# A change to a kernel

A Trainium2 kernel in raw Bass. Each change is traced through the code before it is run; then its result is given, and at the end why.

## The inputs

From the reference program:

~~~python
D_MODEL = 1024
BATCH = 1
SEQ = 512
DEPTH = 2
A_HEADS = 4
A_DK = 128
A_DV = 128
A_KD = A_HEADS * A_DK
A_WIDTH = A_HEADS * A_DV
A_CHUNK = 64
B_Q_HEADS = 8
B_KV_HEADS = 2
B_HEAD_DIM = 64
B_WIDTH = B_Q_HEADS * B_HEAD_DIM
B_KV_WIDTH = B_KV_HEADS * B_HEAD_DIM
WINDOW = 128
ROPE_DIM = B_HEAD_DIM // 4
ROPE_THETA = 500000.0
AB_IN_WIDTH = 2 * A_KD + 2 * A_WIDTH + B_WIDTH + 2 * B_KV_WIDTH
AB_OUT_WIDTH = A_WIDTH + B_WIDTH
POOL_WINDOWS = (2, 4, 8, 16)
POOL_GROUPS = 4
POOL_GROUP = D_MODEL // POOL_GROUPS
D_FF = 2816
CONV_WIDTH = 3
N_EVEN = (DEPTH + 1) // 2
N_ODD = DEPTH // 2
ALPHA = (2.0 * DEPTH) ** 0.25
BETA = (8.0 * DEPTH) ** -0.25
LN_EPS = 1e-5
RMS_EPS = 1e-6
F32 = jnp.float32
CTX_LEN = 256
GRID_W = 64
N_EVEN_2 = (DEPTH + 1) // 2
N_ODD_2 = DEPTH // 2
N_MOD = 6
EPS = 1e-6
MIX_WIDTH = D_MODEL
FOURIER_WIDTH = MIX_WIDTH // 2
FOURIER_GROUPS = 4
FOURIER_GROUP_DIM = FOURIER_WIDTH // FOURIER_GROUPS
GLA_HEADS = 4
GLA_DV = GLA_VAL_WIDTH // GLA_HEADS
def setup_inputs(seed=0):
    out = dict(first_inputs(seed))
    for name, value in second_inputs(seed + 1).items():
        if name != "x":
            out[name + "_2"] = value
    return out
def setup_inputs(seed=0):
    import zlib
    import numpy as np
    out = dict(_drawn_inputs(seed))
    spreads = {}
    factors = {'hgrn_norm_g': 8.0,
     'attn_sinks': 8.0,
     'pool_scale': 8.0,
     'ffn_conv_b': 8.0,
     'g_norm_mix_2': 3.739,
     'g_norm_ffn_2': 3.175,
     'g_norm_final_2': 2.723,
     'g_gla_out_2': 7.183,
     'g_q_2': 8.0,
     'g_k_2': 8.0,
     'b_ffn_conv_2': 3.739}
    for name, (base, spread) in spreads.items():
        noise = np.random.default_rng([zlib.crc32(name.encode()), seed]).standard_normal(out[name].shape)
        drawn = base * np.exp(spread * noise) if base else spread * noise
        out[name] = __import__('jax').numpy.asarray(drawn.astype(out[name].dtype))
    for name, factor in factors.items():
        out[name] = (out[name] * factor).astype(out[name].dtype)
    return out
~~~

## The kernel

This version passes the check below. Parts that the changes do not touch are left out, as marked.

~~~python
from contextlib import ExitStack, contextmanager
import numpy as np
import concourse.bass as bass
from concourse import mybir
F32 = mybir.dt.float32
F32R = mybir.dt.float32r
I32 = mybir.dt.int32
U8 = mybir.dt.uint8
ALU = mybir.AluOpType
ACT = mybir.ActivationFunctionType
AX = mybir.AxisListType
P = 128
D = 1024
KD = D // P
CTX, LAT = 256, 512
TALL = CTX + LAT
CHUNK = 128
# ... lines 18 to 21 left out
NMOD = 6 * KD
JW = 192
JOBS = 6 * D // JW
START_JOBS = -(-2 * D // JW)
# ... lines 26 to 37 left out
class Ticket:
    def __init__(self, counter, value, loop):
        self.counter, self.value, self.loop = counter, value, loop
class Counter:
    def __init__(self, name, sem):
        self.name, self.sem, self.value = name, sem, 0
# ... lines 44 to 46 left out
class Program:
# ... lines 48 to 53 left out
    def wait(self, engine, *tickets):
        due = []
        for t in tickets:
            if t is None:
                continue
            value = t.value
            if t.loop is not None and t.loop.closed:
                value += (t.loop.count - 1) * t.loop.strides.get(t.counter.name, 0)
            inside = t.loop is not None and not t.loop.closed
            key = (engine, t.counter.name, inside)
            if self.waited.get(key, -1) >= value:
                continue
            self.waited[key] = value
            if inside:
                value = self.engines[engine].snap(value + t.loop.index * t.loop.strides.get(t.counter.name, 0))
            due.append((t.counter.sem, value))
        for sem, value in due:
            self.engines[engine].wait_ge(sem, value)
    def previous(self, t):
        return Ticket(t.counter, t.value - t.loop.strides[t.counter.name], t.loop)
    def done(self, name, instruction, step=1):
        c = self.counters[name]
        instruction.then_inc(c.sem, step)
        c.value += step
        return Ticket(c, c.value, self.loop)
    def at(self, name):
        return Ticket(self.counters[name], self.counters[name].value, self.loop)
    def pe(self, instruction):
        return self.done("pe", instruction)
    def act(self, instruction):
        return self.done("act", instruction)
    def dve(self, instruction):
        return self.done("dve", instruction)
    def pool(self, instruction):
        return self.done("pool", instruction)
    @contextmanager
    def repeat(self, count, **strides):
        start = {k: c.value for k, c in self.counters.items()}
        self.waited = {}
        with self.nc.Fori(0, count) as i:
            loop = self.loop = Loop(i, count, strides)
            yield i
        made = {k: c.value - start[k] for k, c in self.counters.items() if c.value != start[k]}
        assert made == strides, f"a pass of this loop adds {made}"
        loop.closed, self.loop, self.waited = True, None, {}
        for k, n in strides.items():
            self.counters[k].value += (count - 1) * n
class Kernel:
    def __init__(self, nc, ctx, ins, out):
        self.nc, self.ins, self.out = nc, ins, out
        self.p = Program(nc, ctx)
# ... lines 105 to 110 stand in the diff
        self.free_hl = [None, None]
        self.free_ps = [[], []]
        sb = lambda name, shape, dt=F32: ctx.enter_context(nc.sbuf_tensor(name, shape, dt))
        self.x = sb("x", [P, KD, TALL])
        self.h_hi = sb("h_hi", [P, KD, TALL], F32R)
        self.h_lo = sb("h_lo", [P, KD, TALL], F32R)
        self.w_raw = [sb(f"w_raw{i}", [P, FG * P]) for i in range(2)]
        self.w_hi = [sb(f"w_hi{i}", [P, FG * P], F32R) for i in range(2)]
        self.w_lo = [sb(f"w_lo{i}", [P, FG * P], F32R) for i in range(2)]
        self.ones = sb("ones", [P, P])
        self.ident = sb("ident", [P, P])
        self.mods1 = sb("mods1", [P, 2, NMOD])
        self.mods2 = sb("mods2", [P, 2, NMOD, 2])
        self.small = sb("small", [P, SMALL_COLS])
        self.mean = sb("mean", [P, LAT])
        self.rstd = sb("rstd", [P, TALL])
        self.coef = sb("coef", [P, 4, 2, KD])
        self.c_act = sb("c_act", [P, 3 * KD])
        self.rows = nc.dram_tensor("mod_rows", (4, 2, 6 * D), F32, kind="Internal").ap()
        self.modulations_done = []
        self.columns_read = None
        self.tmp = [sb(f"tmp{i}", [P, LAT]) for i in range(2)]
        self.ps = ctx.enter_context(nc.psum_tensor("ps", [P, 8, BANK], F32))
        self.x_done = self.h_done = self.coef_read = self.bank_free = self.mods_made = self.rstd_free = None
        self.h_plain = [None] * KD
        self.x_tile, self.tmp_free = [None] * KD, [[], []]
    def col(self, name, i=0, n=1):
        at = SMALL[name][0] + i
        return self.small[:, at:at + n]
    def fetch_tile(self, s, name, n, kt):
# ... lines 141 to 147 left out
    def split_tile(self, s, kt):
        p, nc = self.p, self.nc
        raw, hi, lo = (t[s][:, 0:kt * P] for t in (self.w_raw, self.w_hi, self.w_lo))
        p.wait("act", self.loaded[s], self.free_hl[s])
        high = p.act(nc.scalar.activation(hi, raw, ACT.Copy))
        p.wait("dve", high)
        self.low[s] = self.free_w[s] = p.dve(nc.vector.tensor_tensor(lo, raw, hi.bitcast(F32), ALU.subtract))
# ... lines 155 to 190 left out
    both = [(0, CTX, 0), (CTX, LAT, 1)]
    return both if tokens == TALL else both[1:]
class Stream:
    def __init__(self, k, name, first, count, hi, lo, tokens, ready=None):
        self.k, self.name, self.first, self.count, self.kt = k, name, first, count, ORDER[k.tile][2]
        self.hi, self.lo, self.tokens = hi, lo, tokens
        self.ready = list(k.h_ready[:self.kt]) if ready is None else ready
        self.kept = {}
        self.jobs = self.made = None
        assert ORDER[k.tile][:2] == (name, first) and ORDER[k.tile + count - 1][:2] == (name, first + count - 1)
    def host(self, jobs):
        self.jobs = jobs
        jobs.start(self.k.tile % 2)
        return self
    def hosted(self, n, back):
        return not isinstance(n, int) or 0 <= n - back < self.jobs.count
    def product(self, s, low, ps):
        k, p, nc = self.k, self.k.p, self.k.nc
        p.wait("pe", low, *k.free_ps[s])
        wh = k.w_hi[s][:, 0:self.kt * P].rearrange("p (k n) -> p k n", n=P)
        wl = k.w_lo[s][:, 0:self.kt * P].rearrange("p (k n) -> p k n", n=P)
        for c in range(self.kt):
            if self.ready:
                p.wait("pe", self.ready[c])
            for n, (a, b) in enumerate(((wh, self.hi), (wh, self.lo), (wl, self.hi))):
# ... lines 216 to 223 left out
    def step(self, n, s, consume):
        k = self.k
        ps = k.ps[:, 2 * s:2 * s + 2, :]
        product = self.product(s, k.low[s], ps)
# ... lines 228 to 236 left out
        if self.jobs is not None:
            if self.hosted(n, 2):
                self.jobs.store(n - 2, s)
            if self.hosted(n, 1):
                self.jobs.reduce(1 - s)
        k.add_sums()
        if self.made is not None:
            self.take(n - 1, 1 - s, consume)
        if self.jobs is not None and self.hosted(n, 0):
            self.jobs.compute(n, s)
        self.made = product
    def take(self, n, s, consume):
        self.k.free_ps[s] = list(consume(n, s, self.k.ps[:, 2 * s:2 * s + 2, :], self.made))
    def run(self, consume, **strides):
# ... lines 251 to 253 left out
        if self.jobs is not None:
            nv = len(self.jobs.vectors)
# ... lines 256 to 265 left out
        if self.jobs is not None:
            passes = min(passes, (self.jobs.count - peeled) // 2)
        if passes < 2:
            tiles(range(count))
        else:
            tiles(range(peeled))
            with p.repeat(passes, **total) as i:
                carry = lambda t: t and Ticket(t.counter, t.value, p.loop)
# ... lines 274 to 276 left out
                k.low = [carry(t) for t in k.low]
                k.loaded = [carry(t) for t in k.loaded]
                self.kept = {name: carry(t) for name, t in self.kept.items()}
                self.made = carry(self.made)
                if self.jobs is not None:
                    self.jobs.kept = {name: carry(t) for name, t in self.jobs.kept.items()}
                    self.jobs.made = carry(self.jobs.made)
# ... lines 284 to 288 left out
        if self.jobs is not None:
            for n in range(count, self.jobs.count + 2):
                slot = (s0 + n) % 2
                self.jobs.store(n - 2, slot)
                if self.hosted(n, 1):
                    self.jobs.reduce(1 - slot)
            k.modulations_done = self.jobs.read_all()
class Sums:
    def __init__(self, k, tokens, square):
        self.k, self.tokens, self.square, self.count = k, tokens, square, 0
    def add(self, f, written):
        k, p, nc = self.k, self.k.p, self.k.nc
        first, stop = self.count == 0, self.count == KD - 1
        if first:
            p.wait("pe", k.ones_set, k.bank_free, k.columns_read)
        self.count += 1
        for t0, tn, bank in segments(self.tokens):
            value = k.x[:, f, t0:t0 + tn]
            i = k.next_tmp()
            if self.square:
                p.wait("act", written, *k.tmp_free[i])
                squared = p.act(nc.scalar.activation(k.tmp[i][:, 0:tn], value, ACT.Square))
                p.wait("pe", squared)
                value = k.tmp[i][:, 0:tn]
            else:
                p.wait("pe", written)
            self.done = p.pe(nc.tensor.matmul(k.ps[:, 6 + (bank if self.tokens == TALL else 0), 0:tn], k.ones[:, :],
                                              value, start=first, stop=stop))
            if self.square:
                k.tmp_free[i] = [self.done]
# ... lines 319 to 326 left out
class Modulations:
    def __init__(self, space, block, layer, first, count, vectors):
# ... lines 329 to 331 left out
        self.raw, self.part, self.term, self.made = space.raw, space.part, space.term, None
        self.acc, self.row = ([t[:, 0:nv, :] for t in ts] for ts in (space.acc, space.row))
        self.kept = {"stored0": k.p.at("r0"), "stored1": k.p.at("r1")}
        self.after = list(k.modulations_done)
    def fetch(self, j, s, *after):
# ... lines 337 to 344 left out
        self.kept[f"loaded{s}"] = p.done(f"m{s}", k.nc.sync.dma_start(
# ... lines 346 to 349 left out
    def compute(self, j, s):
        k, p, nc = self.k, self.k.p, self.k.nc
        static = isinstance(j, int)
        ready = [self.kept[f"loaded{s}"], self.kept.get(f"reduced{s}"), k.c_done if static else None]
        c = lambda v, kk: k.c_act[:, v * KD + kk:v * KD + kk + 1]
        made = [None] * len(self.vectors)
# ... lines 356 to 370 left out
        parts, made = made[-1], [None] * len(self.vectors)
# ... lines 372 to 384 left out
        self.made = made[-1]
        if not static or j + 2 < self.count:
            self.fetch(j + 2, s, self.made)
    def reduce(self, s):
        k, p, nc = self.k, self.k.p, self.k.nc
        p.wait("pe", self.made, self.kept.get(f"taken{s}"), k.ones_set)
# ... lines 391 to 393 left out
        self.kept[f"reduced{s}"] = p.pe(last)
    def store(self, j, s):
        k, p, nc = self.k, self.k.p, self.k.nc
        p.wait("act", self.kept[f"reduced{s}"], self.kept[f"stored{s}"])
        n = len(self.vectors) * JW
        row = self.row[s][:, :, :].rearrange("p v n -> p (v n)")
        read = self.kept[f"taken{s}"] = p.act(nc.scalar.activation(row, k.ps[0:1, 4 + s, 0:n], ACT.Copy))
# ... lines 401 to 407 left out
        self.kept[f"stored{s}"] = p.done(
            f"r{s}", nc.sync.dma_start(out.unsqueeze(0), self.row[s][:, :, :]), 16)
        self.stores = [self.kept["stored0"], self.kept["stored1"]]
    def read_all(self):
        return [self.made, *self.stores]
class Stages(Kernel):
# ... lines 414 to 421 left out
    def condition_start(self):
# ... lines 423 to 425 left out
        with ExitStack() as ctx:
            jobs = Modulations(Space(self, ctx, "start"), 0, 0, 0, START_JOBS, [0])
            jobs.start(0)
            for n in range(jobs.count):
                jobs.compute(n, n % 2)
                jobs.reduce(n % 2)
                jobs.store(n, n % 2)
            self.modulations_done = jobs.read_all()
        self.columns_of(0, 0, [0], 0, 2 * KD)
    def rotary_table(self, i):
# ... lines 436 to 442 left out
        p.wait("dve", self.angles, self.rstd_free, *self.tmp_free[i])
        made = p.dve(nc.vector.tensor_scalar(turns, ang, float(1.0 / TWO_PI), quarter, ALU.mult, ALU.add))
        p.wait("dve", made)
        made = p.dve(nc.vector.tensor_scalar(turns, turns, 12582912.0, -12582912.0, ALU.add, ALU.add))
# ... lines 447 to 452 left out
        made = p.dve(nc.vector.tensor_scalar(dst, dst, quarter * TWO_PI, 3.1415925, ALU.add, ALU.min))
# ... lines 454 to 457 left out
    def columns_of(self, block, layer, vectors, f0, f1):
        p, nc = self.p, self.nc
        n, nv = f1 - f0, len(vectors)
        mods = self.mods1 if block == 0 else self.mods2
        turn = self.rstd[0:NMOD, 0:2 * P].rearrange("f (v c) -> f v c", v=2)
        rows = self.rows[block * 2 + layer, :, :].rearrange("v (f c) -> v f c", c=P)
        for v in range(nv):
            p.wait("sp", *self.modulations_done, self.rstd_free)
            loaded = p.done("turn", nc.sync.dma_start(turn[0:n, v, :], rows[ROW_OF[vectors[v]], f0:f1, :]), 16)
        p.wait("pe", loaded, self.columns_read)
        for v in range(nv):
            last = nc.tensor.matmul(self.ps[:, 7, v * n:(v + 1) * n], turn[0:n, v, :], self.ident[0:n, 0:n],
                                    is_transpose=True, start=True, stop=True)
        self.rstd_free = turned = p.pe(last)
        p.wait("dve", turned, self.consts)
        bias = self.col("ada_b" if block == 0 else "mod_b", layer * NMOD + f0, n)
        for v in range(nv):
            out = mods[:, layer, f0:f1] if block == 0 else mods[:, layer, f0:f1, SEG_OF[vectors[v]]]
            made = p.dve(nc.vector.tensor_tensor(out, self.ps[:, 7, v * n:(v + 1) * n], bias, ALU.add))
        self.columns_read = self.mods_made = made
        p.wait("dve", made)
        for m in (KD, 4 * KD):
            if f0 <= m < f1:
                for v in range(nv):
                    out = mods[:, layer, m:m + KD] if block == 0 else mods[:, layer, m:m + KD, SEG_OF[vectors[v]]]
                    self.mods_made = p.dve(nc.vector.tensor_scalar(out, out, 1.0, None, ALU.add))
    def mod(self, block, layer, m, f, seg=1):
        at = m * KD + f if isinstance(f, int) else f + m * KD
        at = slice(at, at + 1) if isinstance(at, int) else bass.ds(at, 1)
        if block == 0:
            return self.mods1[:, layer, at]
        return self.mods2[:, layer, at, seg]
    def split(self, f, t0, tn, value, made):
        p, nc = self.p, self.nc
        hi, lo = self.h_hi[:, f, t0:t0 + tn], self.h_lo[:, f, t0:t0 + tn]
        p.wait("act", made)
        high = p.act(nc.scalar.activation(hi, value, ACT.Copy))
# ... lines 495 to 500 stand in the diff
            p, nc = self.p, self.nc
            p.wait("dve", product, x_ready if isinstance(n, int) else None)
            for t0, tn, bank in segments(tokens):
                g = self.mod(block, layer, m, n, seg=bank) if gate is None else gate(n)
                x = self.x[:, n if isinstance(n, int) else bass.ds(n, 1), t0:t0 + tn]
                if not isinstance(n, int):
                    x = x.rearrange("p o t -> p (o t)")
                done = p.dve(nc.vector.scalar_tensor_tensor(x, ps[:, bank, 0:tn], g, x, ALU.mult, ALU.add))
            self.x_done = done
            if self.sums is not None:
                self.due.append((n, done))
            return (done,)
        return consume
    def reciprocal_root(self, r, total, width, eps, made):
        p, nc = self.p, self.nc
        p.wait("act", made, self.rstd_free)
        log = self.bank_free = p.act(nc.scalar.activation(r, total, ACT.Ln, scale=1.0 / width, bias=self.col(EPS_COL[eps])))
        p.wait("act", log)
        return p.act(nc.scalar.activation(r, r, ACT.Exp, scale=-0.5))
    def coefficients(self, block, layer, m, which, seg):
        p, nc = self.p, self.nc
        scale, shift = (self.mods1[:, layer, i * KD:(i + 1) * KD] if block == 0 else
                        self.mods2[:, layer, i * KD:(i + 1) * KD, seg] for i in (m + 1, m))
        g, b, ga, ba = (self.coef[:, i, seg, :] for i in range(4))
        p.wait("dve", self.mods_made, self.consts, self.coef_read)
        if block == 1:
            made = p.dve(nc.vector.tensor_tensor(g, scale, self.col(which, layer * KD, KD), ALU.mult))
            p.dve(nc.vector.tensor_copy(b, shift))
            return p.at("dve")
        made = p.dve(nc.vector.tensor_tensor(b, scale, self.col("ln_b", which * KD, KD), ALU.mult))
        p.dve(nc.vector.tensor_tensor(g, scale, self.col("ln_g", which * KD, KD), ALU.mult))
        p.dve(nc.vector.tensor_scalar(ga, self.col("ln_g", which * KD, KD), ALPHA, None, ALU.mult))
        p.dve(nc.vector.tensor_scalar(ba, self.col("ln_b", which * KD, KD), ALPHA, None, ALU.mult))
        p.wait("dve", made)
        return p.dve(nc.vector.tensor_tensor(b, b, shift, ALU.add))
    def modulated(self, f, t0, tn, xr, seg, made, plain=None):
        p, nc = self.p, self.nc
        g, b = self.coef[:, 0, seg, f:f + 1], self.coef[:, 1, seg, f:f + 1]
        i = self.next_tmp()
        h = self.tmp[i][:, 0:tn] if plain is None else plain[:, f, :]
# ... lines 541 to 548 stand in the diff
    def layer_norm(self, which, layer=None, m=None, plain=None):
        p, nc = self.p, self.nc
        t0, tn = CTX, LAT
        mean, r = self.mean[:, :], self.rstd[:, t0:t0 + tn]
        ready = self.coefficients(0, layer, m, which, 1) if m is not None else None
        self.add_sums()
        p.wait("act", self.sums.done)
        made = self.bank_free = p.act(nc.scalar.activation(mean, self.ps[:, 6, 0:tn], ACT.Copy, scale=1.0 / D))
        self.sums = Sums(self, LAT, True)
        for f in range(KD):
            x = self.x[:, f, t0:t0 + tn]
            p.wait("dve", made)
            self.x_tile[f] = p.dve(nc.vector.tensor_tensor(x, x, mean, ALU.subtract))
            self.sums.add(f, self.x_tile[f])
        rstd = self.reciprocal_root(r, self.ps[:, 6, 0:tn], D, LN_EPS, self.sums.done)
        self.sums = None
        p.wait("dve", rstd, ready)
        if m is not None:
            p.wait("pool", ready)
        for f in range(KD):
            x = self.x[:, f, t0:t0 + tn]
            xr = p.dve(nc.vector.tensor_tensor(x, x, r, ALU.mult))
            if m is None:
                p.wait("dve", xr)
                self.x_tile[f] = p.dve(nc.vector.tensor_scalar(x, x, self.col("ln_g", which * KD + f),
                                                               self.col("ln_b", which * KD + f), ALU.mult, ALU.add))
            else:
                value = self.modulated(f, t0, tn, x, 1, xr, plain)
# ... lines 577 to 582 stand in the diff
        p, nc = self.p, self.nc
        g, b = self.coef[:, 0, 1, :], self.coef[:, 1, 1, :]
        p.wait("dve", self.mods_made)
        p.dve(nc.vector.tensor_copy(g, self.mods1[:, 0, KD:2 * KD]))
        ready = p.dve(nc.vector.tensor_copy(b, self.mods1[:, 0, 0:KD]))
        for f in range(KD):
            x = self.x[:, f, LATS]
# ... lines 590 to 595 stand in the diff
        for _, _, bank in segments(tokens):
            ready = self.coefficients(1, layer, m, gain, bank)
        self.add_sums()
        roots = {}
        for t0, tn, bank in segments(tokens):
            roots[bank] = self.reciprocal_root(self.rstd[:, t0:t0 + tn], self.ps[:, 6 + (bank if tokens == TALL else 0), 0:tn],
                                               D, EPS, self.sums.done)
        self.sums = None
        for f in range(KD):
            for t0, tn, bank in segments(tokens):
                x = self.x[:, f, t0:t0 + tn]
                i = self.next_tmp()
                xr = self.tmp[i][:, 0:tn]
                p.wait("dve", roots[bank], ready, *self.tmp_free[i])
                scaled = p.dve(nc.vector.tensor_tensor(xr, x, self.rstd[:, t0:t0 + tn], ALU.mult))
# ... lines 611 to 618 stand in the diff
        with ExitStack() as ctx:
            sb = lambda name, shape, dt=F32: ctx.enter_context(nc.sbuf_tensor(f"{name}_{block}{layer}", shape, dt))
            t_first = TALL - tokens
            g_hi, g_lo = sb("g_hi", [P, FG, tokens], F32R), sb("g_lo", [P, FG, tokens], F32R)
            conv = [sb("conv_u", [P, TALL]), sb("conv_v", [P, TALL])]
            act = sb("silu_u", [P, TALL])
            g = sb("gated", [P, TALL])
            self.job_space = Space(self, ctx, f"{block}{layer}") if hosting else None
            cw, cb, parts = ("fcw", "fcb", 1) if block == 0 else ("cw2", "cb2", 2)
            base_w, base_b = SMALL[cw][0], SMALL[cb][0]
            down_done = self.h_done
            for half in range(2):
                up = Stream(self, f"up{block}{layer}", half * 2 * FG, 2 * FG, self.h_hi, self.h_lo, tokens)
                if hosting:
                    up.host(hosting.pop(0)(self.job_space))
                def taps(j, part, tap):
                    width = parts * 3 * FT
                    at = base_w + layer * width + (part * 3 + tap) * FT + half * FG
                    return self.small[:, at + j:at + j + 1] if isinstance(j, int) else self.small[:, bass.ds(j + at, 1)]
                def bias(j, part):
                    at = base_b + layer * parts * FT + part * FT + half * FG
                    return self.small[:, at + j:at + j + 1] if isinstance(j, int) else self.small[:, bass.ds(j + at, 1)]
                def convolve(j, part, ps, product, kept):
                    out = conv[part]
                    shifts = ((2, 0), (1, 1), (0, 2)) if block == 0 else ((1, 0), (0, 1), (-1, 2))
                    p.wait("act", product, kept)
                    for t0, tn, bank in segments(tokens):
                        centre = next(tap for d, tap in shifts if d == 0)
                        first = p.act(nc.scalar.activation(out[:, t0:t0 + tn], ps[:, bank, 0:tn], ACT.Identity,
                                                           scale=taps(j, part, centre), bias=bias(j, part)))
                    last = first
                    for d, tap in shifts:
# ... lines 651 to 653 left out
                        for t0, tn, bank in segments(tokens):
                            lo, hi = max(d, 0), tn + min(d, 0)
                            o = out[:, t0 + lo:t0 + hi]
                            last = p.dve(nc.vector.scalar_tensor_tensor(o, ps[:, bank, lo - d:hi - d], taps(j, part, tap),
# ... lines 658 to 660 left out
                def consume(n, s, ps, product):
# ... lines 662 to 665 left out
                    if is_u:
                        made = convolve(j, 0, ps, product, up.kept.get("silu"))
                        p.wait("act", made, up.kept.get("gated"))
                        up.kept["silu"] = p.act(nc.scalar.activation(act[:, tall], conv[0][:, tall], ACT.Silu))
                        return (made,)
                    where = j if isinstance(j, int) else bass.ds(j, 1)
                    hi, lo = g_hi[:, where, :], g_lo[:, where, :]
                    if not isinstance(j, int):
                        hi, lo = hi.rearrange("p o t -> p (o t)"), lo.rearrange("p o t -> p (o t)")
                    if block == 1:
                        made = convolve(j, 1, ps, product, up.kept.get("gated"))
                        p.wait("dve", made, up.kept["silu"], up.kept.get("low"))
                        gated = p.dve(nc.vector.tensor_tensor(g[:, tall], act[:, tall], conv[1][:, tall], ALU.mult))
                        read = made
                    else:
                        p.wait("dve", product, up.kept["silu"], up.kept.get("low"))
                        read = gated = p.dve(nc.vector.tensor_tensor(g[:, tall], act[:, tall], ps[:, 1, 0:LAT], ALU.mult))
                    up.kept["gated"] = gated
                    p.wait("act", gated, down_done)
                    high = p.act(nc.scalar.activation(hi, g[:, tall], ACT.Copy))
                    p.wait("dve", high)
                    low = up.kept["low"] = p.dve(nc.vector.tensor_tensor(lo, g[:, tall], hi.bitcast(F32), ALU.subtract))
                    self.g_ready = [*self.g_ready[1:], low]
# ... lines 689 to 712 left out
    def keep(self, dst, tokens, scale=1.0, func=ACT.Copy):
        t_first = TALL - tokens
        def consume(n, s, ps, product):
            p, nc = self.p, self.nc
            p.wait("act", product, self.z_free if isinstance(n, int) else None)
            for t0, tn, bank in segments(tokens):
# ... lines 719 to 721 left out
                self.z_done = p.act(nc.scalar.activation(at, ps[:, bank, 0:tn], func, scale=scale))
            return (self.z_done,)
        return consume
    def straight(self, name, first, count, tokens, consume, **strides):
        Stream(self, name, first, count, self.h_hi, self.h_lo, tokens).run(consume, **strides)
    def decayed_products(self, steps, att, masks, q, k, combs, diagonal, units, made, zeroed, scale=1.0,
# ... lines 728 to 731 left out
        def prepare(i):
# ... lines 733 to 742 left out
            p.dve(nc.vector.tensor_tensor(cc[:, :, left], mid, bb[:, :, left], ALU.subtract))
            ready = p.dve(nc.vector.tensor_tensor(cc[:, :, right], bb[:, :, right], mid, ALU.subtract))
# ... lines 745 to 770 left out
    def products_to(self, att, lhs, rhs, units, made, mask):
        p, nc = self.p, self.nc
        last = None
        for b0 in range(0, len(units), 8):
            pair = (b0 // 8) % 2
            group = units[b0:b0 + 8]
            p.wait("pe", made, self.att_free[pair])
            for i, (rows, cols) in enumerate(group):
                out = self.ps[:, 4 + 2 * pair + i // 4, (i % 4) * P:(i % 4 + 1) * P]
                last = nc.tensor.matmul(out, lhs[rows, cols], rhs[rows, cols], start=True, stop=True)
            last = p.pe(last)
            p.wait("dve", last)
            n = len(group)
            got = self.ps[:, 4 + 2 * pair:6 + 2 * pair, :].rearrange("p b (i t) -> p (b i) t", t=P)[:, 0:n, :]
            self.att_free[pair] = self.att_done = p.dve(nc.vector.copy_predicated(
                att[:, b0:b0 + n, :], mask.unsqueeze(1).to_broadcast([P, n, P]), got))
        return last
    def even_mixer1(self):
        p, nc, ins = self.p, self.nc, self.ins
        self.z_free = None
        NC = LAT // CHUNK
        with ExitStack() as ctx:
            sb = lambda name, shape, dt=F32: ctx.enter_context(nc.sbuf_tensor(name, shape, dt))
            z = sb("z1", [P, 22, LAT])
            v = sb("v1", [P, NC, 5 * P])
            with ExitStack() as inner:
                st = Stream(self, "in1", 0, 22, self.h_hi, self.h_lo, LAT)
                st.host(Modulations(Space(self, inner, "in1"), 0, 0, START_JOBS, JOBS - START_JOBS, [0]))
                keep = self.keep(z, LAT)
                def consume(n, s, ps, product):
                    kept = keep(n, s, ps, product)
                    if isinstance(n, int) and n in (19, 20):
# ... lines 803 to 813 stand in the diff
            self.rotation_loaded = p.done("turn", nc.sync.dma_start(self.rotation, ins["rot1"]), 16)
            z_done = self.z_done
            self.hgrn(ins, z, v, z_done)
            self.window_attention(ins, z, zk, v, z_done)
            self.sums = Sums(self, LAT, False)
            self.straight("out1", 0, KD, LAT, self.residual(0, 0, 2, LAT), dve=2)
    def hgrn(self, ins, z, v, z_done):
        p, nc = self.p, self.nc
        H, NC = 4, LAT // CHUNK
        W = H * LAT
        with ExitStack() as ctx:
            sb = lambda name, shape, dt=F32: ctx.enter_context(nc.sbuf_tensor(name, shape, dt))
            flat = lambda a, i: a[:, i:i + H, :].rearrange("p h t -> p (h t)")
            q, f, gate = flat(z, 0), flat(z, 4), flat(z, 8)
            k = sb("hk", [P, W])
            b = sb("hb", [P, W])
            comb = sb("hcomb", [P, W])
            att = sb("hatt", [P, H * NC, P])
            kd_t = flat(z, 18).rearrange("p (n c) -> p n c", c=P)
            state = f.rearrange("p (h c v) -> p h c v", h=H, c=NC)
            reset = self.mean
            masks = sb("hmasks", [P, LEVELS + 1, P], U8)
            lb = sb("hlb", [P, 4 * H])
            loaded = self.load(reset[:, :], ins["reset1"], self.angles_read)
            loaded, zeroed = self.load_masks(masks, "masks1", att, None)
# ... lines 839 to 845 stand in the diff
            p.wait("dve", made)
            made = p.dve(nc.vector.tensor_tensor(prob, e, raw, ALU.mult))
            p.wait("dve", made)
            made = p.dve(nc.vector.tensor_tensor(raw, prob, prob, ALU.subtract))
            p.wait("dve", made)
            lower = p.dve(nc.vector.tensor_scalar(one_less, raw, -1.0, 1.0, ALU.mult, ALU.add))
            p.wait("dve", self.kept)
            made = p.dve(nc.vector.tensor_scalar(f, f, -1.0, 40.0, ALU.mult, ALU.min))
            p.wait("act", made, *self.modulations_done)
            made = p.act(nc.scalar.activation(k[:, :], f, ACT.Exp))
            p.wait("act", made)
            made = p.act(nc.scalar.activation(f, k[:, :], ACT.Ln, bias=1.0))
            p.wait("act", made)
            made = p.act(nc.scalar.activation(f, f, ACT.Exp, scale=-1.0))
            p.wait("dve", made, lower)
            made = p.dve(nc.vector.tensor_tensor(k[:, :], k[:, :], f, ALU.mult))
            p.wait("dve", made)
            for h in range(H):
                at = slice(h * LAT, (h + 1) * LAT)
                p.dve(nc.vector.tensor_scalar(k[:, at], k[:, at], one_less[:, h:h + 1], None, ALU.mult))
                gates = p.dve(nc.vector.tensor_scalar(f[:, at], f[:, at], one_less[:, h:h + 1], raw[:, h:h + 1],
                                                      ALU.mult, ALU.add))
            p.wait("act", gates)
            logs = p.act(nc.scalar.activation(f, f, ACT.Ln))
            silu = p.act(nc.scalar.activation(gate, gate, ACT.Silu))
            p.wait("dve", logs, loaded)
            for h in range(H):
                at = slice(h * LAT, (h + 1) * LAT)
                summed = p.dve(nc.vector.tensor_tensor_scan(b[:, at], reset[:, :], f[:, at], 0.0, ALU.mult, ALU.add))
            units = [(slice(0, P), slice(h * LAT + c * CHUNK, h * LAT + (c + 1) * CHUNK))
# ... lines 876 to 881 left out
            made = p.dve(nc.vector.tensor_tensor(v3(comb[:, :]), ends.to_broadcast([P, H * NC, CHUNK]), v3(b[:, :]), ALU.subtract))
# ... lines 883 to 895 left out
            p.wait("pe", self.evicted, self.att_free[0], self.att_free[1])
# ... lines 897 to 920 left out
            for h, at in enumerate(heads):
                p.wait("act", outs[h], kd_read, zero)
                copied = p.act(nc.scalar.activation(comb[:, at], self.ps[:, 4 + h, :], ACT.Copy))
# ... lines 924 to 933 left out
            for h, at in enumerate(heads):
# ... lines 935 to 939 left out
                self.h_done = self.split(h, CTX, LAT, o, made)
            self.att_free = [self.h_done, self.h_done]
    def transposes(self, dst, src, units, made):
        p, nc = self.p, self.nc
        for b0 in range(0, len(units), 8):
            pair = (b0 // 8) % 2
            group = units[b0:b0 + 8]
            p.wait("pe", made, self.att_free[pair])
# ... lines 948 to 955 left out
            self.att_free[pair] = self.evicted = p.act(nc.scalar.activation(dst[:, b0:b0 + n, 0:rows_n], got, ACT.Copy))
        return last
    def window_attention(self, ins, z, zk, v, z_done):
        p, nc = self.p, self.nc
        NB, QT, NQ = LAT // P, 4, 8
        with ExitStack() as ctx:
# ... lines 962 to 971 left out
            loaded = self.load(mask[:, :], ins["wmask"], self.h_done)
            rotated, roped = [], None
            for j in range(QT + 1):
                x = z[:, 12 + j, :] if j < QT else zk[:, 0, :]
                bank = j % 2
                p.wait("pe", self.rotation_loaded, z_done, *((rotated[j - 2],) if j > 1 else self.free_ps[j]))
                got = p.pe(nc.tensor.matmul(self.ps[:, bank, :], rot[:, 0, :], x, start=True, stop=True))
                p.wait("dve", got, self.tables, roped, self.h_done)
# ... lines 980 to 984 left out
            self.tmp_free = [[roped], [roped]]
            for g in range(2):
                p.wait("pe", roped, *rotated, self.h_done)
                got = p.pe(nc.tensor.matmul(self.ps[:, 4 + g, :], rot[:, 1 + g, :], zk[:, 0, :], start=True, stop=True))
                p.wait("act", got)
                keys = p.act(nc.scalar.activation(kk[:, g, :], self.ps[:, 4 + g, :], ACT.Copy))
# ... lines 991 to 994 left out
            free_s, free_pt = [self.h_done, self.h_done], [self.h_done, self.h_done]
# ... lines 996 to 1005 left out
            def softmax(n, scored):
# ... lines 1007 to 1018 left out
                p.dve(nc.vector.tensor_tensor(es[:, :], self.col("sinks", 0, NQ), m[:, :], ALU.subtract))
                made = p.dve(nc.vector.tensor_tensor(sn, sn, m[:, :].unsqueeze(2).to_broadcast([P, NQ, nk]), ALU.subtract))
# ... lines 1021 to 1032 left out
            for n in range(NB):
# ... lines 1034 to 1047 left out
                moved = p.act(nc.scalar.activation(pn[:, 0:nu, :], ps[:, 0:nu // 4, :].rearrange("p b (i t) -> p (b i) t", t=P),
                                                   ACT.Copy))
# ... lines 1050 to 1058 left out
                mixed_out = p.act(nc.scalar.activation(o[:, :, n * P:(n + 1) * P], ps[:, 0, :].rearrange("p (i t) -> p i t", t=P),
                                                       ACT.Copy))
# ... lines 1061 to 1065 left out
            for f in range(QT):
                self.h_done = self.split(4 + f, CTX, LAT, o[:, f, :], free)
            self.att_free = [self.h_done, self.h_done]
    def pool_mixer(self, layer, which):
        p, nc, ins = self.p, self.nc, self.ins
        with ExitStack() as ctx:
# ... lines 1072 to 1096 left out
            for f in range(KD):
                src, made = wide[f - 6] if f >= 6 else window(f, wins[2 * (f % 2):2 * (f % 2) + 2])
                p.wait("dve", made)
                made = p.dve(nc.vector.scalar_tensor_tensor(src, src, 1.0 / (2 << (f // 2)), h[:, f, :], ALU.mult, ALU.subtract))
                self.h_done = wins_free[f % 2] = self.split(f, CTX, LAT, src, made)
            for g in range(4):
                at = slice(2 * g, 2 * g + 2)
                Stream(self, "pool", 2 * g, 2, self.h_hi[:, at, :], self.h_lo[:, at, :], LAT, self.h_ready[at]).run(
# ... lines 1105 to 1107 left out
    def even_mixer2(self):
        p, nc, ins = self.p, self.nc, self.ins
        T = TALL
        with ExitStack() as ctx:
# ... lines 1112 to 1114 left out
            with ExitStack() as inner:
                more = inner.enter_context(nc.sbuf_tensor("z2more", [P, 8, T], F32))
                self.z_free = self.h_done
                self.straight("in2", 0, 9, T, self.keep(z, T), act=4)
                self.straight("in2", 9, 8, T, self.keep(more, T), act=4)
                z_done = self.z_done
                for f in range(4):
                    units = [(slice(0, P), slice(t * P, (t + 1) * P)) for t in range(T // P)]
                    self.transposes(v[:, :, f * P:(f + 1) * P], more[:, f, :], units, z_done)
                self.z_free = self.evicted
                self.fourier(inner, more, z_done)
# ... lines 1126 to 1128 left out
    def fourier(self, ctx, more, z_done):
# ... lines 1130 to 1136 left out
        p.wait("sp", *self.tmp_free[0])
# ... lines 1138 to 1142 left out
        for g in range(4):
            p.wait("pe", loaded, z_done, done, self.att_free[0], self.att_free[1])
# ... lines 1145 to 1149 left out
            rows = p.act(nc.scalar.activation(a, self.ps[:, 4:7, :].rearrange("p b (i c) -> p (b i) c", c=2 * P), ACT.Copy))
# ... lines 1151 to 1161 left out
            p.act(nc.scalar.activation(f[:, 0:CTX], self.ps[:, 4, 0:CTX], ACT.Copy))
            made = p.act(nc.scalar.activation(f[:, CTX:TALL], self.ps[:, 5, 0:LAT], ACT.Copy))
            done = self.split(g, 0, TALL, f, made)
        self.h_done = done
        self.att_free = [done, done]
    def gla(self, z, v):
# ... lines 1168 to 1170 left out
        with ExitStack() as ctx:
# ... lines 1172 to 1182 left out
            start = self.h_done
# ... lines 1184 to 1188 left out
            def gates(d):
                loga, e, b0 = logas[d], b[d][:, :], 4 - 4 * d
                p.wait("pe", wg_loaded, self.h_done, *self.free_ps[0], *self.free_ps[1])
# ... lines 1192 to 1201 left out
                if d == 1:
                    self.tmp_free[0], self.free_ps = [got], [[x], [x]]
# ... lines 1204 to 1210 left out
                made = p.dve(nc.vector.scalar_tensor_tensor(loga, loga, 0.0, e, ALU.min, ALU.subtract))
# ... lines 1212 to 1215 left out
                if d == 1:
                    p.wait("dve", made)
                    n3 = lambda a: a.rearrange("p (n c) -> p n c", c=CHUNK)
                    made = p.dve(nc.vector.tensor_tensor(e, e, loga, ALU.subtract))
# ... lines 1220 to 1237 left out
            kept = p.dve(nc.vector.tensor_copy(ends[:, 0, :].unsqueeze(2), v3(e0)[:, :, CHUNK - 1:CHUNK]))
            p.wait("dve", kept)
            made = p.dve(nc.vector.tensor_tensor(v3(comb[:, :]), ends[:, 0, :].unsqueeze(2).to_broadcast([P, 2 * NC, CHUNK]), v3(e0), ALU.subtract))
# ... lines 1241 to 1250 left out
            p.wait("act", kept)
# ... lines 1252 to 1254 left out
            made = p.dve(nc.vector.tensor_tensor(v3(e1), ends[:, 1, :].unsqueeze(2).to_broadcast([P, 2 * NC, CHUNK]), v3(e1), ALU.subtract))
# ... lines 1256 to 1269 left out
            for n in range(NC - 1):
                for d in range(2):
                    c, nxt = orders[d][n], orders[d][n + 1]
                    bank = 4 + 2 * d + n % 2
                    p.wait("pe", *stepped, self.att_free[0], self.att_free[1])
# ... lines 1275 to 1286 left out
            for h in range(H):
# ... lines 1288 to 1300 left out
                for t0, tn, bank in segments(T):
                    copied = p.act(nc.scalar.activation(o[:, t0:t0 + tn], self.ps[:, b0 + bank, 0:tn], ACT.Copy))
                p.wait("act", copied)
                for t0, tn, bank in segments(T):
                    i = self.next_tmp()
                    p.wait("act", *self.tmp_free[i])
# ... lines 1307 to 1310 left out
                    self.tmp_free[i] = [summed]
# ... lines 1312 to 1321 left out
                self.h_done = self.split(4 + h, 0, T, o, made)
                free_o[h % 2] = self.h_done
            self.att_free = [self.h_done, self.h_done]
    def attention(self):
# ... lines 1326 to 1328 left out
        with ExitStack() as ctx:
# ... lines 1330 to 1337 left out
            self.z_free = self.h_done
            self.load(cos[:, :], ins["cos2"], self.h_done)
# ... lines 1340 to 1345 left out
            z_done = self.z_done
            for f in range(2):
                units = [(slice(0, P), slice(t * P, (t + 1) * P)) for t in range(NS)]
                self.transposes(v[:, :, f * P:(f + 1) * P], vf[:, f, :], units, z_done)
            z_done = self.evicted
# ... lines 1351 to 1354 left out
            roots, rooted, logs, summed = [], [], [z_done] * 4, []
            for i in range(len(parts) + 1):
                if i < len(parts):
# ... lines 1358 to 1360 left out
                    p.wait("act", z_done, *self.tmp_free[tmp_i])
# ... lines 1362 to 1364 left out
                    self.tmp_free[tmp_i] = [summed[i]]
# ... lines 1366 to 1395 left out
            free_bank, free_t = [z_done, z_done], [logs[0], logs[1]]
# ... lines 1397 to 1425 left out
            for h in range(NH):
                sl = h % 2
                ready = probs[sl]
                for j in range(NS):
# ... lines 1430 to 1437 left out
                    else:
                        p.wait("act", got, free_pt, normed[-1])
                        free_t[0] = p.act(nc.scalar.activation(pt[:, j, :], self.ps[:, 4, :], ACT.Copy))
# ... lines 1441 to 1451 left out
                copied = p.act(nc.scalar.activation(o[:, sl, :], self.ps[:, 6 + sl, :], ACT.Copy))
                free_o[sl] = self.h_done = self.split(h, CTX, LAT, o[:, sl, :], copied)
            self.att_free = [self.h_done, self.h_done]
            self.free_ps = [[self.h_done], [self.h_done]]
# ... lines 1456 to 1468 left out
def build(nc, ins, out):
    with ExitStack() as ctx:
        k = Stages(nc, ctx, ins, out)
        k.att_free, k.z_free = [None, None], None
# ... lines 1473 to 1481 left out
        k.ffn(0, 0, LAT, Sums(k, LAT, False), [
# ... lines 1483 to 1486 left out
            lambda: k.columns_of(0, 1, [0], 0, NMOD)])
        k.pool_mixer(1, 1)
        k.layer_norm(2, 1, 3)
        k.ffn(0, 1, LAT, Sums(k, LAT, False), [
# ... lines 1491 to 1494 left out
            lambda: (k.columns_of(1, 0, [1, 2], 0, NMOD), k.columns_of(1, 1, [1, 2], 0, 2 * KD),
                     k.columns_of(1, 1, [2], 2 * KD, NMOD))])
# ... lines 1497 to 1560 left out
def layout(inputs):
# ... lines 1562 to 1593 left out
    low = np.concatenate([w[:, 2048:2064], np.zeros((D, P - 16), np.float32)], 1)
    a["in2"] = tiles(np.concatenate([w[:, 512:1024], w[:, 1536:2048], low, w[:, 1024:1536], w[:, 0:512]], 1))
# ... lines 1596 to 1611 left out
~~~

## The check

Each version is built for the chip and then run in the instruction-level simulator with its race detector on. The run must end, and the outputs must be finite and agree with the reference within bounds. A version can fail by a data race, a semaphore race, a deadlock, NaN or inf, wrong values, a read of memory that it has not written, or a refusal by the build. The simulator fills memory that was never written with NaN and refuses most reads of bytes that still belong to an earlier tile.

## Change 1, to the kernel above

~~~diff
--- before.py
+++ after.py
@@ -105,6 +105,7 @@
         self.tile = 0
         self.loaded, self.low = [None, None], [None, None]
         self.h_ready = [None] * KD
+        self.rest = None
         self.sums, self.due = None, []
         self.tmp_turn = 0
         self.free_w = [None, None]
@@ -495,6 +496,22 @@
         p.wait("dve", high)
         self.h_ready[f] = p.dve(nc.vector.tensor_tensor(lo, value, hi.bitcast(F32), ALU.subtract))
         return self.h_ready[f]
+    def split_later(self, f, t0, tn, value, made, i):
+        p, nc = self.p, self.nc
+        hi, lo = self.h_hi[:, f, t0:t0 + tn], self.h_lo[:, f, t0:t0 + tn]
+        p.wait("act", made)
+        high = p.act(nc.scalar.activation(hi, value, ACT.Copy))
+        self.split_rest()
+        self.rest = (f, i, lo, value, hi, high)
+    def split_rest(self):
+        if self.rest is None:
+            return
+        p, nc = self.p, self.nc
+        f, i, lo, value, hi, high = self.rest
+        p.wait("dve", high)
+        low = p.dve(nc.vector.tensor_tensor(lo, value, hi.bitcast(F32), ALU.subtract))
+        self.h_ready[f] = self.h_done = low
+        self.tmp_free[i], self.rest = [low], None
     def residual(self, block, layer, m, tokens, gate=None):
         x_ready = self.x_done
         def consume(n, s, ps, product):
@@ -541,8 +558,7 @@
         p.wait("dve", made, *(self.tmp_free[i] if plain is None else ()))
         value = p.dve(nc.vector.tensor_scalar(h, xr, g, b, ALU.mult, ALU.add))
         if plain is None:
-            self.h_done = self.split(f, t0, tn, h, value)
-            self.tmp_free[i] = [self.h_done]
+            self.split_later(f, t0, tn, h, value, i)
         else:
             self.h_done = self.h_plain[f] = value
         return value
@@ -577,6 +593,7 @@
                 p.wait("pool", value)
                 self.x_tile[f] = p.pool(nc.gpsimd.tensor_scalar(x, x, self.coef[:, 2, 1, f:f + 1], self.coef[:, 3, 1, f:f + 1],
                                                                 ALU.mult, ALU.add))
+        self.split_rest()
         self.rstd_free = xr
         self.x_done = self.coef_read = self.x_tile[KD - 1]
     def modulate_first(self):
@@ -590,6 +607,7 @@
             value = self.modulated(f, CTX, LAT, x, 1, ready)
             p.wait("pool", value)
             self.x_tile[f] = p.pool(nc.gpsimd.tensor_scalar(x, x, ALPHA, None, ALU.mult))
+        self.split_rest()
         self.x_done = self.coef_read = self.x_tile[KD - 1]
     def rms_modulate(self, layer, m, gain, tokens):
         p, nc = self.p, self.nc
@@ -611,8 +629,8 @@
                 p.wait("dve", scaled)
                 value = p.dve(nc.vector.tensor_scalar(xr, xr, self.coef[:, 0, bank, f:f + 1], self.coef[:, 1, bank, f:f + 1],
                                                       ALU.mult, ALU.add))
-                self.h_done = self.split(f, t0, tn, xr, value)
-                self.tmp_free[i] = [self.h_done]
+                self.split_later(f, t0, tn, xr, value, i)
+        self.split_rest()
         self.rstd_free = self.coef_read = self.h_done
     def ffn(self, block, layer, tokens, sums, hosting=None):
         p, nc = self.p, self.nc
@@ -803,11 +821,13 @@
                         self.rotary_table(n - 19)
                     return kept
                 st.run(consume, act=2)
-                self.columns_of(0, 0, [0], 2 * KD, NMOD)
+                self.att_free[0] = max((st.jobs.kept[f"taken{s}"] for s in range(2)), key=lambda t: t.value)
             for f in range(5):
                 units = [(slice(0, P), slice(t * P, (t + 1) * P)) for t in range(NC)]
                 self.transposes(v[:, :, f * P:(f + 1) * P], z[:, 17 + f, :], units, self.z_done)
             self.kept, self.z_done = self.z_done, self.evicted
+            self.columns_of(0, 0, [0], 2 * KD, NMOD)
+            self.att_free[1] = self.columns_read
             zk = z[:, 16:17, :]
             self.rotation = self.rstd[:, 0:3 * P].rearrange("p (i c) -> p i c", i=3)
             p.wait("sp", self.rstd_free)
@@ -839,7 +859,7 @@
             raw, e, prob, one_less = (lb[:, i * H:(i + 1) * H] for i in range(4))
             p.wait("dve", self.consts)
             made = p.dve(nc.vector.tensor_tensor(e, self.col("lb_raw", 0, H), self.col("lb_raw", 0, H), ALU.subtract))
-            p.wait("act", made, z_done)
+            p.wait("act", made)
             made = p.act(nc.scalar.activation(e, e, ACT.Exp))
             p.wait("dve", made)
             made = p.dve(nc.vector.reciprocal(raw, e))
~~~

### Trace

1. The diff, in order.
   - `__init__`: `self.rest = None`.
   - New `split_later` / `split_rest`: ACT writes `h_hi[f]` at once. The DVE subtract into `h_lo[f]` is issued one tile later, and sets `h_ready[f]`, `h_done`, `tmp_free[i]`.
   - `modulated`, without `plain`: calls `split_later`.
   - `layer_norm`, `modulate_first`: `split_rest` after the loop.
   - `rms_modulate`: the same, per segment.
   - `even_mixer1`: `columns_of(0,0,[0],16,48)` (bank 7, `rstd`, semaphore `turn`) moves after five `transposes` and outside the `inner` block. `att_free[0]` becomes the larger `taken` ticket, and `att_free[1]` becomes `columns_read`.
   - `hgrn`: the ACT wait on `z_done` before the first Exp goes.

2. Slot reuse in `modulated`. Is `tmp_free[i]` up to date although it is set late? Take slots a, b, a.
   - f=0: `value` goes into tmp a, `high0` is issued, `split_rest` finds None, and rest holds tile 0.
   - f=1: wait on `tmp_free[b]` (from the earlier Sums square, or empty), `value` into b, `high1`, then `split_rest` issues `low0` after `p.wait("dve", high)` and sets `tmp_free[a]=[low0]`.
   - f=2: slot a waits on `low0`, already recorded.
   - f=7: waits on `low5`, issued in f=6's call, and then issues `low6`. The final `split_rest` issues `low7`.
   
   A slot is never taken while its own low is pending, since the pending one always holds the other slot. The alternation closes this.

3. Operands of the late subtract: `value` is a view of `tmp[i]`, not of `x`. The Pool operation rewrites `x` in place after `p.wait("pool", value)`, so in `layer_norm` and `modulate_first` the late low reads nothing that Pool changes. Its reads of `h_hi` and `value` are covered by `p.wait("dve", high)`, and `high` itself waited on `made`. ACT is never asked to wait on a DVE instruction issued later, so there is no cycle.

4. Readers of `h_ready` and `h_done`. `Stream` copies `list(k.h_ready[:self.kt])` at construction. In all three functions `split_rest` precedes the return, so no stale ticket is copied. In `rms_modulate` with two segments, `h_ready[f]` ends as the second segment's low. Both are DVE increments on one strict FIFO queue, so the larger count includes the first, and each low followed its own high. `self.rstd_free = self.coef_read = self.h_done` stands after `split_rest`, hence it is the last low, later than every read of `rstd` and `coef`. With `plain` given, or `m is None`, `rest` is None and the call returns. Plain `split` users never meet a pending rest.

5. `rms_modulate` DVE neighbours: `scaled` writes tmp a, `value` waits on `scaled`, and the preceding `low` touches tmp b and `h_lo`. The wait before `scaled` includes `*self.tmp_free[i]`, two segments old and recorded as in step 2. Disjoint bytes otherwise. In `rotary_table` the wait `*self.tmp_free[i]` finds both slots set by `modulate_first`, whose last `split_rest` came earlier.

6. Banks 4 and 5 at the transposes. Formerly PE reached them after waiting on the `turn` load, which followed `modulations_done`. Now does anything hold PE back from the ACT reads `k.ps[0:1, 4 + s, 0:n]`? `transposes` waits on `self.att_free[pair]`, and NC=4 gives pair 0 only. The new `att_free[0]` is a `taken` ticket. Is `max` by raw `value` sound when loop tickets need correction? JOBS=32, START_JOBS=11, so the hosted count is 21 against 22 tiles. `passes = min(passes, (self.jobs.count - peeled) // 2)` ends the loop by tile 21 at the latest, with two tiles a pass. Tile 21 is then static and stores job 19. The tail `range(22, 23)` stores job 20 in the other slot. Both `taken` entries are therefore tickets made after the loop with true values, the counter having been advanced in `repeat`. The larger is job 20's read, and ACT is FIFO, so it covers the other bank's read as well. The tail does `store(20)`, which waited on `reduced`, so no PE reduction result is lost. Bank conflict closed.

7. Bank 7: `columns_of` makes PE wait on `loaded` and `columns_read`, and the transposes use only pair 0. Afterwards DVE reads bank 7, and its ticket is `columns_read`. Later PE use of pair 1 waits on `att_free[1]`, now exactly that ticket. The `+1.0` operation reads `mods1` only. Its range 16..48 contains m=32, with n=32 rows, as before.

8. Row data: `columns_of` still follows `st.run`, so `modulations_done` holds `made`, `stored0` and `stored1` from `read_all`. SP waits on these before loading `turn`. The Trainium skill states that only the full DMA increment means the data landed; each slot has its own counter r0/r1. The `turn` semaphore is next used for `rotation` after SP waits on `rstd_free`, a PE ticket later than `loaded`, so these two increments are never in flight together.

9. Freed memory. `inner` now closes before `columns_of`. Are its buffers rewritten while stores still read `row`? The transposes write only `v`, allocated before `inner`. `hgrn` allocates over the freed range. Its DVE work comes after `p.wait("dve", turned, ...)`, which chains through PE and SP to all of `modulations_done`. SP loads come after SP's own wait. ACT formerly inherited that order through the transposes' evictions and no longer does. Its first write in `hgrn` is Exp on `e`, after `p.wait("act", made)` with `made` a DVE ticket behind `turned`. The later write to `k` also names `*self.modulations_done`. The engine and waits inside `load_masks` are left out; if its zeroing leaned only on the evictions, the order would be weaker now. No printed line shows that.

10. The dropped `z_done` wait. The skill warns that an engine's own order does not make a read-after-write safe, so each ACT read of ACT-written `z` needs a chain. `f` is first read by DVE after `p.wait("dve", self.kept)`, where `kept` is the stream's `z_done` and covers all tiles. ACT then waits on that `made` before `k`, and `silu` on `gate` (tiles 8..11) comes still later. The removed ticket was the last eviction into `v`, which this Exp does not read. PE readers of `v` have `p.wait("pe", self.evicted, ...)`, an equal or later ACT count.

11. `kd_t` overlays z tiles 18..21, which the PE transposes read. ACT waited on PE before each eviction, and DVE waited on `turned`, a PE ticket after all five transposes. Either writer is ordered after those reads.

12. Weighing. No allocation grows and no new operand kind appears: the ACT copy and DVE subtract have the same form as in `split`. The riskiest new access is the first transpose writing bank 4 without the old detour through `columns_of`, closed by `self.att_free[0] = max(...)` together with the wait in `transposes`. The remaining doubt is the hidden `load_masks` and the freed space. The forecast is that the version passes.

Verdict before the run: it passes the check (chance of passing: 86 in 100).

### Result

The version passed the check.

## Why change 1 passed

A near version failed with a data race:

~~~text
PsumBankConflict: PSUM bank conflict (core 0): PE WRITE(ps) and the earlier Activation READ(ps) both use PSUM bank 4, partitions 0-31, and nothing orders them: the earlier instruction is Activation instruction #88 and engine PE is only synchronized with Activation instructions through #87.
Prior Instruction I-1298 : ACT Activation wait:S[done_r0]>=256 out=[dt.float32@m_row0_in1_set:[[384, 1], [1, 192]]] in=[dt.float32@ps_set+2048:[[4096, 1], [1, 192]], 0, 1, 0] func=ActivationFunctionType.Copy  update:S[done_act]++1
[cut]
~~~

From that version to this one:

~~~diff
--- before.py
+++ after.py
@@ -822,4 +822,5 @@
                     return kept
                 st.run(consume, act=2)
+                self.att_free[0] = max((st.jobs.kept[f"taken{s}"] for s in range(2)), key=lambda t: t.value)
             for f in range(5):
                 units = [(slice(0, P), slice(t * P, (t + 1) * P)) for t in range(NC)]
~~~

The easiest place to break is the first transpose after `st.run`. Before the change, `columns_of` stood in between and made PE wait on `loaded`, behind `modulations_done`. With that call moved later, nothing in it holds PE back from bank 4, which ACT still reads in the last `store` through `k.ps[0:1, 4 + s, 0:n]`; job 19's read of bank 5 is an earlier ACT instruction, and the message shows PE synchronized through #87. The line `self.att_free[0] = max(...)` restores the order, because `transposes` waits on `self.att_free[pair]` and four units use pair 0 only.

The near version differs by exactly that line. Its message names a PE write and the ACT read of bank 4, with output `m_row0_in1`, ACT instruction #88, and PE synchronized only through #87. The wait `S[done_r0]>=256` fits the last job: slot 0 had 6 start stores and 10 earlier stores here, so 16 × 16 = 256, and this is job 20. The PE instruction is not named; a transpose is likely.

The rule, from the message and the Trainium skill's PSUM page, is that two engines must be ordered on one bank and quadrant. The skill's rule that ScalarE is strict FIFO supports one later ticket covering both slots.

On a chip. No chip run of this version is shown, and a pass in the simulator leaves that open.

The trace in hindsight. Step 6 decided it: 32 − 11 = 21 jobs, `range(22, 23)` stores job 20, and the larger `taken` covers both banks. The near run confirms that job 20's read of bank 4 is the exposed one.

Step 5 is false in "the preceding `low` touches tmp b". The order is `scaled`, `value`, then the previous segment's low, so the low just before a new `scaled` used the same slot a. The wait on `*self.tmp_free[i]` orders it, as the step also says.

Step 9 left `load_masks` open, and step 2 took the alternation from `next_tmp`, which is not printed. The pass settles both for the checker only.

To carry over. When a block is moved out from between a PSUM reader on one engine and PE writes to the same banks, list the waits that left with it, and check that the next PE writer's free ticket covers the last read of every bank it reuses, the loop's tail included.
